# A change to a kernel

A Trainium2 kernel in raw Bass. Each change is traced through the code before it is run; then its result is given, and at the end why.

## The inputs

From the reference program:

~~~python
D_MODEL = 1024
BATCH = 1
SEQ = 256
DEPTH = 2
MIX_W = D_MODEL
GROUP_W = MIX_W // 2
N_EVEN = (DEPTH + 1) // 2
N_ODD = DEPTH // 2
RMS_EPS = 1e-6
D_FF = 2816
HG_HEADS = 4
HG_DK = GROUP_W // HG_HEADS
HG_DV = GROUP_W // HG_HEADS
HG_CHUNK = 32
SC_CH = GROUP_W
CONV_W = 3
ML_HEADS = 4
ML_DH = GROUP_W // ML_HEADS
ML_CHUNK = 64
MB_HEADS = 4
MB_DH = GROUP_W // MB_HEADS
MB_BLOCK = 256
MB_TOPK = 3
MB_QCHUNK = 64
ROPE_THETA = 500000.0
ROPE_DIM = MB_DH // 4
AB_IN = 4 * GROUP_W + 3 * SC_CH
CD_IN = 4 * GROUP_W + 2 * ML_HEADS + 3 * GROUP_W
kernel_name = "hybrid_hgrn2_shortconv_mlstm_moba_macaron"
_drawn_inputs = setup_inputs
def setup_inputs(seed: int = 0) -> dict:
    key = jax.random.key(seed)
    ks = jax.random.split(key, 17)
    def dense(k, shape, fan_in):
        return jax.random.normal(k, shape, jnp.float32) * fan_in ** -0.5
    def gain(k, shape):
        return 1.0 + 0.02 * jax.random.normal(k, shape, jnp.float32)
    gate_bias = jnp.stack([0.1 * jax.random.normal(ks[13], (N_ODD, ML_HEADS), jnp.float32),
                           jnp.linspace(3.0, 6.0, ML_HEADS, dtype=jnp.float32)[None, :]
                           + 0.1 * jax.random.normal(ks[14], (N_ODD, ML_HEADS), jnp.float32)], axis=1)
    return {
        "x": jax.random.normal(ks[0], (BATCH, SEQ, D_MODEL), jnp.float32),
        "ffn_norm": gain(ks[1], (DEPTH, 2, D_MODEL)),
        "ffn_w_in": dense(ks[2], (DEPTH, 2, D_MODEL, 2 * D_FF), D_MODEL),
        "ffn_w_out": dense(ks[3], (DEPTH, 2, D_FF, D_MODEL), D_FF),
        "mix_norm": gain(ks[4], (DEPTH, D_MODEL)),
        "ab_w_in": dense(ks[5], (N_EVEN, D_MODEL, AB_IN), D_MODEL),
        "ab_w_out": dense(ks[6], (N_EVEN, MIX_W, D_MODEL), MIX_W),
        "hgrn_lb_logits": 0.1 * jax.random.normal(ks[7], (DEPTH + 1, HG_HEADS * HG_DK), jnp.float32),
        "hgrn_out_norm": gain(ks[8], (N_EVEN, HG_HEADS, HG_DV)),
        "conv_w": dense(ks[9], (N_EVEN, CONV_W, SC_CH), CONV_W),
        "conv_b": 0.02 * jax.random.normal(ks[10], (N_EVEN, SC_CH), jnp.float32),
        "cd_w_in": dense(ks[11], (N_ODD, D_MODEL, CD_IN), D_MODEL),
        "cd_w_out": dense(ks[12], (N_ODD, MIX_W, D_MODEL), MIX_W),
        "mlstm_gate_bias": gate_bias,
        "mlstm_out_norm": gain(ks[15], (N_ODD, ML_HEADS, ML_DH)),
        "final_norm": gain(ks[16], (D_MODEL,)),
    }
def setup_inputs(seed=0):
    import zlib
    import numpy as np
    out = dict(_drawn_inputs(seed))
    spreads = {}
    factors = {'ffn_norm': 3.174,
     'hgrn_lb_logits': 8.0,
     'hgrn_out_norm': 7.911,
     'conv_b': 4.3,
     'mlstm_out_norm': 8.0,
     'final_norm': 2.861}
    for name, (base, spread) in spreads.items():
        noise = np.random.default_rng([zlib.crc32(name.encode()), seed]).standard_normal(out[name].shape)
        drawn = base * np.exp(spread * noise) if base else spread * noise
        out[name] = jnp.asarray(drawn.astype(out[name].dtype))
    for name, factor in factors.items():
        out[name] = (out[name] * factor).astype(out[name].dtype)
    return out
~~~

## The kernel

This version passes the check below. Parts that the changes do not touch are left out, as marked.

~~~python
from contextlib import ExitStack
import numpy as np
import concourse.bass as bass
from concourse import mybir
F32 = mybir.dt.float32
F32R = mybir.dt.float32r
BF16 = mybir.dt.bfloat16
ALU = mybir.AluOpType
ACT = mybir.ActivationFunctionType
AX = mybir.AxisListType
P = 128
D = 1024
S = 256
T = S // P
KD = D // P
F = 2816
G = 512
H = G // P
PAIR = 2 * P
SLOT = KD * PAIR
ITER = F // PAIR
RING = 3
# ... lines 23 to 28 stand in the diff
SLOTS = 12 * ITER + 2 * NMIX
# ... lines 30 to 35 stand in the diff
C_AT = {}
for _n, _w in CONST.items():
    C_AT[_n] = sum(CONST[m] for m in list(CONST)[:list(CONST).index(_n)])
N_CONST = sum(CONST.values())
# ... lines 40 to 65 left out
def build(nc, x, ffn_norm, ffn_w_in, ffn_w_out, mix_norm, ab_w_in, ab_w_out, hgrn_lb_logits, hgrn_out_norm,
          conv_w, conv_b, cd_w_in, cd_w_out, mlstm_gate_bias, mlstm_out_norm, final_norm, consts, out):
    ctx = ExitStack()
    with ctx:
        def sb(name, shape, dt=F32):
            return ctx.enter_context(nc.sbuf_tensor(name, shape, dt))
        def sem(name):
            return ctx.enter_context(nc.semaphore(name))
        raw = sb("raw", [P, RING, SLOT])
        w_hi = sb("w_hi", [P, RING, SLOT], F32R)
        w_lo = sb("w_lo", [P, RING, SLOT], F32R)
        xs = sb("xs", [P, T, D])
        xn = sb("xn", [P, T, D])
# ... lines 79 to 84 left out
        cst = sb("cst", [P, N_CONST])
        prow = sb("prow", [P, P])
        pcol = sb("pcol", [P, N_ROWS])
# ... lines 88 to 92 left out
        ch = ctx.enter_context(nc.psum_tensor("ch", [P, 4, 512], F32))
# ... lines 94 to 96 left out
        ident, ones = const("ident"), const("ones")
        eps_c, one_c = col[:, 0:1], col[:, 1:2]
        half_c, ssq, lnv, rstd = col[:, 63:64], col[:, 2:6], col[:, 6:8], col[:, 56:58]
        lb, oml = col[:, 8:12], col[:, 12:16]
        lbt, lbe = col[:, 16:20], col[:, 20:32]
        gcol = col[:, 32:40]
        nmax, rsum = col[:, 40:48], col[:, 48:56]
        def gain(at):
            return pcol[:, at:at + 1]
# ... lines 106 to 109 left out
        b_q = m4(7)
        b_kt = mix[:, 0, :].rearrange("p (h t d) -> p h t d", h=H, t=T)
        b_at = mix[:, 1, :].rearrange("p (h t d) -> p h t d", h=H, t=T)
        b_v = mix[:, 8, :].rearrange("p (t c) -> p t c", t=T)
        b_s = mix[:, 9:13, :].rearrange("p n c -> p (n c)")[:, 0:7 * G].rearrange("p (c h v) -> p c h v", c=7, h=H)
        b_g = m4(13)
        b_c, b_z = m4(14), mix[:, 2:4, :].rearrange("p n c -> p (n c)")[:, 0:H * (S + 2)].rearrange("p (h s) -> p h s", h=H)
        b_o, b_sq = xn[:, 0, :].rearrange("p (h s) -> p h s", h=H), xn[:, 1, :].rearrange("p (h s) -> p h s", h=H)
        b_u, b_bg, b_rs = m4(5), m4(4), m4(7)
# ... lines 119 to 127 left out
        c_rn = m4(11)
        row = mix[0:H, 11:13, :].rearrange("p n c -> p (n c)").rearrange("p (n s) -> p n s", s=S)
        slot_in = [sem(f"slot_in{r}") for r in range(RING)]
# ... lines 131 to 136 stand in the diff
        lb_sub, lb_exp = sem("lb_sub"), sem("lb_exp")
        dve, actq = sem("dve_order"), sem("act_order")
        x_ready = sem("x_ready")
        ssq_ready = sem("ssq_ready")
        rstd_ready = sem("rstd_ready")
        pool_order = sem("pool_order")
        xn_ready = sem("xn_ready")
        tp_ready = sem("tp_ready")
        xt_ready, xh_ready, xl_ready = sem("xt_ready"), sem("xh_ready"), sem("xl_ready")
        gate_ready, up_ready, gate_silu = sem("gate_ready"), sem("up_ready"), sem("gate_silu")
        hid, hid_hi, hid_lo = sem("hid"), sem("hid_hi"), sem("hid_lo")
        acc_done = sem("acc_done")
        chunk, chunk_out = sem("chunk"), sem("chunk_out")
        y_f, y_h, y_l = sem("y_f"), sem("y_h"), sem("y_l")
        f_ready, lf_ready, b_ready, e_ready, kd_ready, q_ready = (sem(n) for n in ("f_ready", "lf_ready", "b_ready", "e_ready", "kd_ready", "q_ready"))
        hg_at, hg_ev, hg_ds, hg_s, hg_o, hg_oc, hg_ss, hg_rs = (sem(n) for n in ("hg_at", "hg_ev", "hg_ds", "hg_s", "hg_o", "hg_oc", "hg_ss", "hg_rs"))
        gt_mm, gt_na, gt_ln, gt_rows, gt_tp, gt_col, gt_bc, gt_pre, gt_dt = (sem(n) for n in ("gt_mm", "gt_na", "gt_ln", "gt_rows", "gt_tp", "gt_col", "gt_bc", "gt_pre", "gt_dt"))
        mb_rot, mb_cos, mb_qk, mb_s, mb_sm, mb_p, mb_pn, mb_pt, mb_ptc, mb_o = (sem(n) for n in ("mb_rot", "mb_cos", "mb_qk", "mb_s", "mb_sm", "mb_p", "mb_pn", "mb_pt", "mb_ptc", "mb_o"))
        ml_s, ml_w, ml_n, ml_h, ml_sq, ml_ss, ml_ar, ml_rs = (sem(n) for n in ("ml_s", "ml_w", "ml_n", "ml_h", "ml_sq", "ml_ss", "ml_ar", "ml_rs"))
        y_out, out_done = sem("y_out"), sem("out_done")
        def slot3(t, r):
# ... lines 158 to 170 stand in the diff
                sp.dma_start(dst, src).then_inc(slot_in[pos], 16)
            def ffn(f, at):
                win, wout = ffn_w_in[f // 2, f % 2], ffn_w_out[f // 2, f % 2]
                def step(i, first=False):
                    n = FFN_BASE[f] + 3 * i
                    for kind in range(2):
                        load(kind, n + kind, slot3(raw, kind),
                             win[:, bass.ds(kind * F + i * PAIR, PAIR)].rearrange("(k p) n -> p k n", p=P), first)
                    load(2, n + 2, slot2(raw, 2),
# ... lines 180 to 185 stand in the diff
                win, wout = (ab_w_in, cd_w_in)[m][0], (ab_w_out, cd_w_out)[m][0]
                for s in range(14):
                    g, half = (AB_COLS, CD_COLS)[m][s]
                    c0 = g * G + half * PAIR + (2 * H if m == 1 and g >= 4 else 0)
                    n = MIX_BASE[m] + s
                    load(n % RING, n, slot3(raw, n % RING), win[:, c0:c0 + PAIR].rearrange("(k p) n -> p k n", p=P))
# ... lines 192 to 200 left out
            for t in range(T):
                sp.wait_ge(y_out, t + 1)
                sp.dma_start(out[0, t * P:(t + 1) * P, :], xn[:, t, :]).then_inc(out_done, 16)
            sp.wait_ge(out_done, 16 * T)
        @block.gpsimd
        def _(pool):
            pool.memset(zb[:, :], 0.0).then_inc(setup, 1)
            pool.memset(eps_c, EPS).then_inc(setup, 1)
            pool.memset(one_c, 1.0).then_inc(setup, 1)
            pool.memset(half_c, -0.5).then_inc(setup, 1)
            pool.memset(wgate[:, :, :], 0.0).then_inc(setup, 1)
            pool.dma_start(fgain[:, :], final_norm.rearrange("(a n) -> a n", a=1).broadcast_to([P, D])).then_inc(fg_in, 16)
# ... lines 213 to 216 left out
                                   cd_w_in[0][:, 4 * G + H * j:4 * G + H * j + H].rearrange("(k p) n -> p k n", p=P)).then_inc(fg_in, 16)
                pool.dma_start(gbias[:, :], mlstm_gate_bias[0].rearrange("j h -> h j")).then_inc(fg_in, 16)
            for m in range(7):
# ... lines 220 to 233 stand in the diff
                        pool.tensor_tensor(buf[:, :, :], buf[:, :, :], cos, ALU.mult).then_inc(mb_cos, 1)
# ... lines 235 to 242 stand in the diff
                                (C_CW, conv_w[0].rearrange("w (h p) -> (w h) p", p=P)),
                                (C_CB, conv_b[0].rearrange("(h p) -> h p", p=P)),
                                (C_MLN, mlstm_out_norm[0]),
                                (C_LB, hgrn_lb_logits.rearrange("r (h p) -> (r h) p", p=P))):
                    ae.dma_start(prow[at:at + src.shape[0], :], src).then_inc(small_in, 16)
            order = [0]
            def own(ins):
                order[0] += 1
                ins.then_inc(actq, 1)
                ae.wait_ge(actq, order[0])
            def round_slot(pos, landed):
                ae.wait_ge(slot_in[pos], landed)
                ae.activation(w_hi[:, pos, :], raw[:, pos, :], ACT.Copy).then_inc(hi_done, 1)
# ... lines 256 to 259 left out
            def split_in(f, i, kind):
                n = FFN_BASE[f] + RING + kind
                ae.wait_ge((gate_ready, up_ready)[kind], 2 * ITER * f + 2 * i + 2)
                round_slot(n % RING, 16 * (n // RING + 1) + 16 * i)
            def norm(m):
                for t in range(T):
                    for half in range(2):
                        ae.wait_ge(x_ready, 4 * m + 2 * t + half + 1)
                        c = slice(512 * half, 512 * half + 512)
                        ins = ae.activation(xn[:, t, c], xs[:, t, c], ACT.Square, accum_out=ssq[:, 2 * t + half:2 * t + half + 1])
# ... lines 270 to 275 stand in the diff
                    ae.wait_ge(xt_ready, 4 * m + b + 1)
                    ae.activation(x_hi[sl], act[sl], ACT.Copy).then_inc(xh_ready, 1)
            def ffn(f):
                def step(i, last=False, f_first=False):
                    q0 = 2 * ITER * f + 2 * i
                    def hidden(j):
                        ae.wait_ge(hid, q0 + j + 1)
                        ae.activation(y_hi[:, j, :], act[:, j, :], ACT.Copy).then_inc(hid_hi, 1)
                    if not f_first:
                        split_out(f, i)
                    for j in range(2):
                        ae.wait_ge(gate_ready, q0 + j + 1)
                        ae.activation(f_sig[:, j, :], ch[:, 2 * j, 0:S], ACT.Silu).then_inc(gate_silu, 1)
                        if j == 0:
                            hidden(0)
                    if not last:
                        split_in(f, i, 0)
                    hidden(1)
                    if not last:
                        split_in(f, i, 1)
# ... lines 296 to 301 left out
            def after(m, s):
                if s < 0:
                    ae.wait_ge(out_used, OUT_MIX[m])
                elif s < 14:
                    ae.wait_ge(chunk, CHUNKS * m + 2 * s + 2)
                else:
                    ae.wait_ge(out_used, OUT_MIX[m] + s - 13)
                n = MIX_BASE[m] + s + RING
                round_slot(n % RING, 16 * (n // RING + 1))
            def chunks(m, s, *moves):
                for j in range(2):
                    c = 2 * s + j
                    ae.wait_ge(chunk, CHUNKS * m + c + 1)
                    src = ch[:, c % 4, 0:S]
                    for k, (dst, func, scale) in enumerate(moves):
                        ins = ae.activation(dst(j), src, func, scale=scale)
                    ins.then_inc(chunk_out, 1)
                after(m, s)
            def y_split(parts):
                for k0, k1, count in parts:
                    ae.wait_ge(y_f, count)
                    ae.activation(y_hi[:, k0:k1, :], act[:, k0:k1, :], ACT.Copy).then_inc(y_h, 1)
            def mixer_ab():
# ... lines 325 to 359 stand in the diff
                for s in (14, 15, 16):
                    after(0, s)
            def mixer_cd():
                after(1, -1)
# ... lines 364 to 371 left out
                for h in range(H):
# ... lines 373 to 375 left out
                    ae.activation(c_dt[:, h, S:384], c_dt[:, h, S:384], ACT.Exp, bias=gcol[:, H + h:H + h + 1]).then_inc(gt_dt, 1)
# ... lines 377 to 386 left out
                for h in range(H):
                    ae.wait_ge(ml_ar, h + 1)
                    own(ae.activation(c_rn[:, h, :], c_rn[:, h, :], ACT.Ln))
                    ae.activation(c_rn[:, h, :], c_rn[:, h, :], ACT.Exp, scale=-0.5).then_inc(ml_rs, 1)
# ... lines 391 to 402 left out
                for h in range(H):
                    ae.wait_ge(mb_pt, h + 1)
                    ae.activation(c_pt[:, h, :], ch[:, h, 0:384], ACT.Copy).then_inc(mb_ptc, 1)
                after(1, 14)
                for p in range(2):
                    for h in (2 * p, 2 * p + 1):
                        ae.wait_ge(mb_o, h + 1)
                        ae.activation(act[:, 4 + h, :], ch[:, h, 0:S], ACT.Copy).then_inc(y_f, 1)
                    y_split([(4 + 2 * p, 6 + 2 * p, 7 + 2 * p)])
# ... lines 412 to 427 stand in the diff
                elif kind == "ab":
                    mixer_ab()
# ... lines 430 to 433 left out
        def _(v):
            order = [0]
            def own(ins):
                order[0] += 1
                ins.then_inc(dve, 1)
                v.wait_ge(dve, order[0])
            def rest(n, pos, wait_used=True):
                v.wait_ge(hi_done, n + 1)
                v.tensor_tensor(w_lo[:, pos, :], raw[:, pos, :], w_hi[:, pos, :].bitcast(F32), ALU.subtract).then_inc(lo_done, 1)
            def residual(m, scale, t):
                if m:
                    v.wait_ge(acc_done, 2 * (m - 1) + t + 1)
                    for half in range(2):
                        dst = xs[:, t, 512 * half:512 * half + 512]
                        v.scalar_tensor_tensor(out=dst, in0=acc[:, 2 * t + half, :], scalar=scale, in1=dst, op0=ALU.mult, op1=ALU.add).then_inc(x_ready, 1)
            def norm(m, gains, scale):
# ... lines 450 to 456 stand in the diff
                    g = pcol[:, gains + 4 * half:gains + 4 * half + 4].unsqueeze(2).broadcast_to([P, 4, P])
                    v.tensor_tensor(act[:, 4 * half:4 * half + 4, t * P:(t + 1) * P],
                                    ch[:, b, :].rearrange("p (k s) -> p k s", k=4), g, ALU.mult).then_inc(xt_ready, 1)
                def low(b):
# ... lines 461 to 463 left out
                    v.tensor_tensor(x_lo[sl], act[sl], x_hi[sl].bitcast(F32), ALU.subtract).then_inc(xl_ready, 1)
                residual(m, scale, 0)
# ... lines 466 to 471 stand in the diff
                low(1)
                gained(2)
# ... lines 474 to 481 stand in the diff
                        v.wait_ge(gate_silu, q0 + j + 1)
                        v.wait_ge(up_ready, q0 + j + 1)
                        v.tensor_tensor(act[:, j, :], ch[:, 2 * j + 1, 0:S], f_sig[:, j, :], ALU.mult).then_inc(hid, 1)
                        v.wait_ge(hid_hi, q0 + j + 1)
                        v.tensor_tensor(y_lo[:, j, :], act[:, j, :], y_hi[:, j, :].bitcast(F32), ALU.subtract).then_inc(hid_lo, 1)
# ... lines 487 to 505 stand in the diff
            def sigmoid(buf):
                own(v.tensor_scalar(buf, buf, 1.0, None, ALU.add))
                own(v.reciprocal(buf, buf))
            def y_rest(parts):
                for k0, k1, count in parts:
                    v.wait_ge(y_h, count)
                    v.tensor_tensor(y_lo[:, k0:k1, :], act[:, k0:k1, :], y_hi[:, k0:k1, :].bitcast(F32), ALU.subtract).then_inc(y_l, 1)
            def mixer_ab():
                def forget(p):
                    h = slice(2 * p, 2 * p + 2)
                    v.wait_ge(chunk_out, 2 * p + 2)
                    own(v.tensor_scalar(b_f[:, h, :], b_f[:, h, :], 0.5, 0.5, ALU.mult, ALU.add))
                    for a in (2 * p, 2 * p + 1):
                        v.tensor_scalar(b_f[:, a, :], b_f[:, a, :], oml[:, a:a + 1], lb[:, a:a + 1], ALU.mult, ALU.add).then_inc(dve, 1)
                    order[0] += 2
                    v.wait_ge(dve, order[0])
                    v.tensor_scalar(b_kc[:, h, :], b_f[:, h, :], -1.0, 1.0, ALU.mult, ALU.add).then_inc(f_ready, 1)
                def cumulate(p):
# ... lines 524 to 530 left out
                    for a in (2 * p, 2 * p + 1):
                        bb = b_b[:, a, :].rearrange("p (c s) -> p c s", s=HGC)
                        ins = v.tensor_tensor(b_lf[:, a, :].rearrange("p (c s) -> p c s", s=HGC),
                                              bb[:, :, HGC - 1:HGC].broadcast_to([P, S // HGC, HGC]), bb, ALU.subtract)
                    ins.then_inc(b_ready, 1)
                def keys(p):
                    h = slice(2 * p, 2 * p + 2)
                    v.wait_ge(e_ready, p + 1)
                    own(v.tensor_tensor(b_kd[:, h, :], b_kc[:, h, :], b_b[:, h, :], ALU.mult))
# ... lines 540 to 546 stand in the diff
                    for c in range(4 * t, min(4 * t + 4, 7)):
                        for h in range(H):
                            src = acc[:, c % 4, h * P:(h + 1) * P]
                            if c == 0:
                                ins = v.tensor_copy(b_s[:, 0, h, :], src)
                            else:
                                ins = v.scalar_tensor_tensor(out=b_s[:, c, h, :], in0=b_s[:, c - 1, h, :],
                                                             scalar=b_eb[:, h, c * HGC + HGC - 1:c * HGC + HGC], in1=src, op0=ALU.mult, op1=ALU.add)
                            ins.then_inc(dve, 1)
# ... lines 556 to 589 stand in the diff
                            ins = v.tensor_scalar(b_c[:, h, :], b_z[:, h, 2:S + 2], gain(C_CW + 2 * H + h), gain(C_CB + h), ALU.mult, ALU.add)
                        else:
                            ins = v.scalar_tensor_tensor(out=b_c[:, h, :], in0=b_z[:, h, w:S + w], scalar=gain(C_CW + w * H + h), in1=b_c[:, h, :], op0=ALU.mult, op1=ALU.add)
# ... lines 593 to 610 stand in the diff
                v.wait_ge(gt_mm, 1)
                v.wait_ge(fg_in, 64)
                v.tensor_scalar(row[:, 0, :], acc[0:H, 0, 0:S], gbias[:, 0:1], None, ALU.add)
                own(v.tensor_scalar(row[:, 1, :], acc[32:32 + H, 0, 0:S], gbias[:, 1:2], None, ALU.add))
                v.scalar_tensor_tensor(out=row[:, 2, :], in0=row[:, 1, :], scalar=-1.0, in1=row[:, 1, :], op0=ALU.mult, op1=ALU.min).then_inc(gt_na, 1)
# ... lines 616 to 624 left out
                v.tensor_tensor(row[:, 7, :], row[:, 6, :], row[:, 4, :], ALU.subtract).then_inc(gt_rows, 1)
                v.tensor_scalar(c_oe[:, :, :], c_oe[:, :, :], 0.5, 0.5, ALU.mult, ALU.add).then_inc(dve, 1)
# ... lines 627 to 631 left out
                for h in range(H):
                    v.wait_ge(gt_bc, h + 1)
                    v.tensor_tensor(c_dt[:, h, 0:S], acc[:, h, 0:S], const("m_ji")[:, 0:S], ALU.add)
                    v.tensor_tensor(c_dt[:, h, S:384], acc[:, h, P:S], const("m_ji")[:, S:384], ALU.add).then_inc(gt_pre, 1)
                for s in (4, 5, 6):
                    after(1, s)
                for h in range(H):
                    v.wait_ge(ml_s, h + 1)
                    v.wait_ge(gt_dt, h + 1)
                    v.tensor_tensor(c_dt[:, h, :], acc[:, h, 0:384], c_dt[:, h, :], ALU.mult).then_inc(ml_w, 1)
# ... lines 642 to 654 left out
                for h in range(H):
                    v.wait_ge(ml_rs, h + 1)
                    own(v.scalar_tensor_tensor(out=c_h[:, h, :], in0=c_h[:, h, :], scalar=gain(C_MLN + h), in1=c_rn[:, h, :], op0=ALU.mult, op1=ALU.mult))
                    ins = v.tensor_tensor(act[:, h, :], c_h[:, h, :], c_oe[:, h, :], ALU.mult)
                    if h % 2:
                        ins.then_inc(y_f, 1)
                sin = const("sin").unsqueeze(1).broadcast_to([P, 2, S])
                def rotary(n, buf):
                    for half in range(2):
                        v.wait_ge(mb_rot, 2 * n + half + 1)
                        ins = v.tensor_tensor(c_rs[:, n, 512 * half:512 * half + 512].rearrange("p (h s) -> p h s", h=2),
# ... lines 666 to 670 left out
                    v.tensor_tensor(buf[:, :, :], buf[:, :, :], c_rs[:, n, :].rearrange("p (h s) -> p h s", h=H), ALU.add).then_inc(mb_qk, 1)
# ... lines 672 to 678 left out
                for h in range(H):
# ... lines 680 to 683 left out
                    v.tensor_scalar(nmax[:, 2 * h:2 * h + 2], nmax[:, 2 * h:2 * h + 2], -(P ** -0.5), None, ALU.mult).then_inc(mb_sm, 1)
                for h in range(H):
                    v.wait_ge(mb_p, h + 1)
                    own(v.reciprocal(rsum[:, 2 * h:2 * h + 2], rsum[:, 2 * h:2 * h + 2]))
                    v.tensor_scalar(c_p[:, h, 0:P], c_p[:, h, 0:P], rsum[:, 2 * h:2 * h + 1], None, ALU.mult)
                    v.tensor_scalar(c_p[:, h, P:384], c_p[:, h, P:384], rsum[:, 2 * h + 1:2 * h + 2], None, ALU.mult).then_inc(mb_pn, 1)
# ... lines 690 to 715 stand in the diff
            for kind, f in PHASES:
                norm(m, gains[m], scale)
                m += 1
                if kind == "ffn":
                    ffn(f)
# ... lines 721 to 724 left out
                scale = 0.5 if kind == "ffn" else 1.0
            for t in range(T):
                residual(6, scale, t)
            v.wait_ge(fg_in, 64)
# ... lines 729 to 735 stand in the diff
            def three(dst, l_hi, l_lo, r_hi, r_lo, start, stop):
                pe.matmul(dst, l_hi, r_hi, start=start, stop=False, skip_group_check=True)
                pe.matmul(dst, l_hi, r_lo, start=False, stop=False, skip_group_check=True)
                return pe.matmul(dst, l_lo, r_hi, start=False, stop=stop, skip_group_check=True)
            def channels(dst, pos, j, first=None):
                c = slice(j * P, (j + 1) * P)
                for t in ((None,) if first is None else range(T)):
                    i = slice(0, S) if t is None else slice(t * P, (t + 1) * P)
                    if t is not None:
                        pe.wait_ge(xl_ready, 4 * first + 2 * t + 2)
# ... lines 746 to 764 left out
            def norm(m):
                for t in range(T):
                    pe.wait_ge(xn_ready, 2 * m + t + 1)
# ... lines 768 to 771 left out
            def ffn(f, m):
                def step(i, last=False, first=None):
                    q0 = 2 * ITER * f + 2 * i
                    n0 = FFN_BASE[f] + 3 * i
                    for j in range(2):
                        if j == 0:
                            pe.wait_ge(lo_done, n0 + 1)
                        channels(ch[:, 2 * j, 0:S], 0, j, first if j == 0 else None).then_inc(gate_ready, 1)
                        if j == 0:
                            pe.wait_ge(lo_done, n0 + 2)
                        channels(ch[:, 2 * j + 1, 0:S], 1, j).then_inc(up_ready, 1)
                    pe.wait_ge(lo_done, n0 + 3)
                    for j in range(2):
                        pe.wait_ge(hid_lo, q0 + j + 1)
                        ins = project(2, [(j, j)], False, last and j == 1)
                    if not last:
                        ins.then_inc(out_used, 1)
# ... lines 789 to 794 left out
            def slot(m, s, first=None):
                n = MIX_BASE[m] + s
                pe.wait_ge(lo_done, n + 1)
                for j in range(2):
                    c = 2 * s + j
                    if c >= 4:
                        pe.wait_ge(chunk_out, CHUNKS * m + c - 3)
                    dst = ch[:, c % 4, 0:S]
                    if s in TOK[m]:
                        ins = tokens(dst, n % RING, j)
                    else:
                        ins = channels(dst, n % RING, j, first if c == 0 else None)
                    ins.then_inc(chunk, 1)
            def out_slot(m, s, y_count):
                n = MIX_BASE[m] + 14 + s
                pe.wait_ge(lo_done, n + 1)
                pe.wait_ge(y_l, y_count)
                k0 = (AB_ROWS, CD_ROWS)[m][s]
                ins = project(n % RING, [(0, k0), (1, k0 + 1)], s == 0, s == 3)
# ... lines 814 to 820 stand in the diff
                for h in range(H):
                    for t in range(T):
                        pe.transpose(acc[:, h, t * P:(t + 1) * P], b_kc[:, h, t * P:(t + 1) * P], ident)
                    for t in range(T):
# ... lines 825 to 843 stand in the diff
                        pe.matmul(acc[:, h, t * P:(t + 1) * P], b_v[:, t, h * P:(h + 1) * P], b_at[:, h, t, :], start=True, stop=False, skip_group_check=True)
                        for c in range(max(4 * t, 1), 4 * t + 4):
# ... lines 846 to 857 stand in the diff
            def mixer_cd():
                slot(1, 0, 4)
# ... lines 860 to 877 left out
                pe.wait_ge(chunk_out, CHUNKS + 12)
# ... lines 879 to 883 left out
                pe.wait_ge(chunk_out, CHUNKS + 16)
# ... lines 885 to 896 left out
                def rotate(n, buf, moved):
                    for half in range(2):
                        pe.wait_ge(chunk_out, CHUNKS + moved + 2 * half)
# ... lines 900 to 912 left out
                pe.wait_ge(chunk_out, 2 * CHUNKS)
# ... lines 914 to 919 left out
                for h in range(H):
                    pe.wait_ge(mb_ptc, h + 1)
                    g = slice(h * P, (h + 1) * P)
                    pe.matmul(ch[:, h, 0:S], c_v[:, 0, g], c_pt[:, h, 0:S], start=True, stop=False, skip_group_check=True)
# ... lines 924 to 933 stand in the diff
                norm(m)
                if kind == "ffn":
                    if m:
                        pe.wait_ge(x_ready, 4 * m + 4)
                m += 1
# ... lines 939 to 944 stand in the diff
_INS = ["x", "ffn_norm", "ffn_w_in", "ffn_w_out", "mix_norm", "ab_w_in", "ab_w_out", "hgrn_lb_logits", "hgrn_out_norm",
        "conv_w", "conv_b", "cd_w_in", "cd_w_out", "mlstm_gate_bias", "mlstm_out_norm", "final_norm"]
# ... lines 947 to 957 left out
~~~

## The check

Each version is built for the chip and then run in the instruction-level simulator with its race detector on. The run must end, and the outputs must be finite and agree with the reference within bounds. A version can fail by a data race, a semaphore race, a deadlock, NaN or inf, wrong values, a read of memory that it has not written, or a refusal by the build. The simulator fills memory that was never written with NaN and refuses most reads of bytes that still belong to an earlier tile.

## Change 1, to the kernel above

~~~diff
--- before.py
+++ after.py
@@ -23,6 +23,7 @@
 NMIX = 18
 HGC = 32
 EPS = 1e-6
+ROOT_D = 32.0
 MASKED = -1e30
 FFN_BASE = [0, 3 * ITER + NMIX, 6 * ITER + NMIX, 9 * ITER + 2 * NMIX]
 MIX_BASE = [3 * ITER, 9 * ITER + NMIX]
@@ -30,6 +31,7 @@
 OUT_FFN = [0, ITER + 2, 2 * ITER + 1, 3 * ITER + 3]
 OUT_MIX = [ITER - 1, 3 * ITER]
 PHASES = [("ffn", 0), ("ab", 0), ("ffn", 1), ("ffn", 2), ("cd", 1), ("ffn", 3)]
+FIRST_SLOT = [(FFN_BASE if kind == "ffn" else MIX_BASE)[f] for kind, f in PHASES]
 CHUNKS = 28
 C_FFN, C_MIX, C_HGN, C_CW, C_CB, C_MLN, C_LB, N_ROWS = 0, 32, 48, 52, 64, 68, 72, 84
 CONST = dict(ident=128, ones=128, m_ij=384, m_ji=384, bd=128, reset=256, cos=256, sin=256, rot=128, sel=512)
@@ -131,6 +133,7 @@
         hi_done = sem("hi_done")
         lo_done = sem("lo_done")
         out_used = sem("out_used")
+        ident_in = sem("ident_in")
         small_in, x_in, const_in, fg_in = sem("small_in"), sem("x_in"), sem("const_in"), sem("fg_in")
         setup = sem("setup")
         prow_t, pcol_done = sem("prow_t"), sem("pcol_done")
@@ -158,13 +161,15 @@
             return t[:, r, :].rearrange("p (k n) -> p k n", k=KD)
         def slot2(t, r):
             return t[:, r, :].rearrange("p (r n) -> p r n", r=2)
-        AB_COLS = [(1, 0), (1, 1), (0, 0), (0, 1), (3, 0), (3, 1), (2, 0), (2, 1), (5, 0), (5, 1), (6, 0), (6, 1), (4, 0), (4, 1)]
+        AB_COLS = [(1, 0), (1, 1), (2, 0), (2, 1), (0, 0), (0, 1), (3, 0), (3, 1), (5, 0), (5, 1), (6, 0), (6, 1), (4, 0), (4, 1)]
         CD_COLS = [(3, 0), (3, 1), (0, 0), (0, 1), (1, 0), (1, 1), (2, 0), (2, 1), (4, 0), (4, 1), (5, 0), (5, 1), (6, 0), (6, 1)]
         AB_ROWS, CD_ROWS = [0, 2, 4, 6], [0, 2, 4, 6]
-        TOK = (6, 7), (6, 7, 12, 13)
+        TOK = (2, 3), (6, 7, 12, 13)
         block = ctx.enter_context(nc.Block())
         @block.sync
         def _(sp):
+            for t in range(T):
+                sp.dma_start(xs[:, t, :], x[0, t * P:(t + 1) * P, :]).then_inc(x_in, 16)
             def load(pos, n, dst, src, first=False):
                 if not first:
                     sp.wait_ge(lo_done, n - (RING - 1))
@@ -180,6 +185,7 @@
                          wout[bass.ds(i * PAIR, PAIR), :].rearrange("(r p) n -> p r n", p=P), first)
                 if f == 0:
                     step(0, True)
+                    sp.dma_start(cst[:, P:N_CONST], consts[:, P:N_CONST]).then_inc(const_in, 16)
                 with sp.Fori(1 if f == 0 else 0, ITER) as i:
                     step(i)
             def mixer(m):
@@ -220,14 +226,11 @@
                 for t in range(T):
                     n = 2 * m + t
                     pool.wait_ge(ssq_ready, n + 1)
-                    pool.tensor_tensor(lnv[:, t:t + 1], ssq[:, 2 * t:2 * t + 1], ssq[:, 2 * t + 1:2 * t + 2], ALU.add).then_inc(pool_order, 1)
-                    pool.wait_ge(pool_order, 3 * n + 1)
-                    pool.tensor_scalar(lnv[:, t:t + 1], lnv[:, t:t + 1], 1.0 / D, EPS, ALU.mult, ALU.add).then_inc(pool_order, 1)
-                    pool.wait_ge(pool_order, 3 * n + 2)
-                    pool.tensor_tensor(rstd[:, t:t + 1], lnv[:, t:t + 1], half_c, ALU.pow).then_inc(pool_order, 1)
-                    pool.wait_ge(pool_order, 3 * n + 3)
-                    pool.sem_inc(rstd_ready, 1)
+                    pool.tensor_scalar(lnv[:, t:t + 1], ssq[:, 2 * t:2 * t + 1], ssq[:, 2 * t + 1:2 * t + 2], EPS * D, ALU.add, ALU.add).then_inc(pool_order, 1)
+                    pool.wait_ge(pool_order, n + 1)
+                    pool.tensor_tensor(rstd[:, t:t + 1], lnv[:, t:t + 1], half_c, ALU.pow).then_inc(rstd_ready, 1)
                 if m == 4:
+                    pool.wait_ge(const_in, 16)
                     cos = const("cos").unsqueeze(1).broadcast_to([P, H, S])
                     for n, buf in enumerate((c_q, c_k)):
                         pool.wait_ge(mb_rot, 2 * n + 2)
@@ -235,8 +238,7 @@
         @block.scalar
         def _(ae):
             def loads():
-                ae.dma_start(xs[:, :, :], x[0].rearrange("(t p) d -> p t d", p=P)).then_inc(x_in, 16)
-                ae.dma_start(cst[:, :], consts).then_inc(const_in, 16)
+                ae.dma_start(cst[:, 0:P], consts[:, 0:P]).then_inc(ident_in, 16)
                 for at, src in ((C_FFN, ffn_norm.rearrange("l j (k p) -> (l j k) p", p=P)),
                                 (C_MIX, mix_norm.rearrange("l (k p) -> (l k) p", p=P)),
                                 (C_HGN, hgrn_out_norm[0]),
@@ -270,6 +272,8 @@
                     ins.then_inc(ssq_ready, 1)
                 if m == 6:
                     return
+                if m == 0:
+                    round_slot(0, 16)
                 for b in range(4):
                     t, half = b // 2, b % 2
                     sl = (slice(None), slice(4 * half, 4 * half + 4), slice(t * P, (t + 1) * P))
@@ -325,35 +329,39 @@
                 after(0, -1)
                 for s in (0, 1):
                     chunks(0, s, (lambda j: b_f[:, 2 * s + j, :], ACT.Tanh, 0.5))
-                for s in (2, 3):
-                    chunks(0, s, (lambda j: b_q[:, 2 * s - 4 + j, :], ACT.Silu, 1.0))
-                for s in (4, 5):
-                    chunks(0, s, (lambda j: b_g[:, 2 * s - 8 + j, :], ACT.Silu, 1.0))
                 ae.preload_act_table_set("natural_log_exp_and_others")
+                ae.wait_ge(lb_sub, 1)
+                ae.activation(lbe, lbe, ACT.Exp).then_inc(lb_exp, 1)
                 for p in range(2):
                     ae.wait_ge(f_ready, p + 1)
                     ae.activation(b_lf[:, 2 * p:2 * p + 2, :], b_f[:, 2 * p:2 * p + 2, :], ACT.Ln).then_inc(lf_ready, 1)
+                chunks(0, 2, (lambda j: b_v[:, j, 0:PAIR], ACT.Copy, 1.0))
                 for p in range(2):
                     h = slice(2 * p, 2 * p + 2)
                     ae.wait_ge(b_ready, p + 1)
                     ae.activation(b_lf[:, h, :], b_lf[:, h, :], ACT.Exp)
                     own(ae.activation(b_eb[:, h, :], b_b[:, h, :], ACT.Exp))
                     ae.activation(b_b[:, h, :], b_b[:, h, :], ACT.Exp, scale=-1.0).then_inc(e_ready, 1)
+                chunks(0, 3, (lambda j: b_v[:, j, PAIR:2 * PAIR], ACT.Copy, 1.0))
+                ae.preload_act_table_set("silu_and_others")
+                for s in (4, 5):
+                    chunks(0, s, (lambda j: b_q[:, 2 * s - 8 + j, :], ACT.Silu, 1.0))
                 for s in (6, 7):
-                    chunks(0, s, (lambda j: b_v[:, j, (s - 6) * PAIR:(s - 5) * PAIR], ACT.Copy, 1.0))
+                    chunks(0, s, (lambda j: b_g[:, 2 * s - 12 + j, :], ACT.Silu, 1.0))
+                ae.preload_act_table_set("natural_log_exp_and_others")
                 for s in (8, 9):
                     chunks(0, s, (lambda j: b_c[:, 2 * s - 16 + j, :], ACT.Copy, 1.0))
-                chunks(0, 10, (lambda j: b_u[:, j, :], ACT.Copy, 1.0))
                 for h in range(H):
                     ae.wait_ge(hg_o, h + 1)
                     ae.activation(b_o[:, h, :], acc[:, h, 0:S], ACT.Copy)
                     ae.activation(b_sq[:, h, :], acc[:, h, 0:S], ACT.Square).then_inc(hg_oc, 1)
-                chunks(0, 11, (lambda j: b_u[:, 2 + j, :], ACT.Copy, 1.0))
+                chunks(0, 10, (lambda j: b_u[:, j, :], ACT.Copy, 1.0))
                 for h in range(H):
                     ae.wait_ge(hg_ss, h + 1)
                     own(ae.activation(b_rs[:, h, :], acc[:, h, 0:S], ACT.Ln, bias=eps_c, scale=1.0 / P))
                     ae.activation(b_rs[:, h, :], b_rs[:, h, :], ACT.Exp, scale=-0.5).then_inc(hg_rs, 1)
                 ae.preload_act_table_set("silu_and_others")
+                chunks(0, 11, (lambda j: b_u[:, 2 + j, :], ACT.Copy, 1.0))
                 for s in (12, 13):
                     chunks(0, s, (lambda j: b_bg[:, 2 * s - 24 + j, :], ACT.Copy, 1.0))
                     y_split(([(0, 4, 1), (4, 6, 2)], [(6, 8, 3)])[s - 12])
@@ -412,16 +420,14 @@
                 for s in (15, 16):
                     after(1, s)
             loads()
-            ae.preload_act_table_set("natural_log_exp_and_others")
+            ae.preload_act_table_set("silu_and_others")
             ae.wait_ge(setup, 4)
-            for n in range(RING):
-                round_slot(n, 16)
-            ae.wait_ge(lb_sub, 1)
-            ae.activation(lbe, lbe, ACT.Exp).then_inc(lb_exp, 1)
-            ae.preload_act_table_set("silu_and_others")
             m = 0
             for kind, f in PHASES:
                 norm(m)
+                if m == 0:
+                    for n in range(1, RING):
+                        round_slot(n, 16)
                 m += 1
                 if kind == "ffn":
                     ffn(f)
@@ -450,7 +456,7 @@
                 def scaled(t):
                     v.wait_ge(rstd_ready, 2 * m + t + 1)
                     v.wait_ge(x_ready, 4 * m + 2 * t + 2)
-                    v.tensor_scalar(xn[:, t, :], xs[:, t, :], rstd[:, t:t + 1], None, ALU.mult).then_inc(xn_ready, 1)
+                    v.tensor_scalar(xn[:, t, :], xs[:, t, :], rstd[:, t:t + 1], ROOT_D, ALU.mult, ALU.mult).then_inc(xn_ready, 1)
                 def gained(b):
                     t, half = b // 2, b % 2
                     v.wait_ge(tp_ready, 4 * m + b + 1)
@@ -466,6 +472,8 @@
                 residual(m, scale, 1)
                 scaled(0)
                 scaled(1)
+                if m == 0:
+                    rest(0, 0)
                 gained(0)
                 gained(1)
                 low(0)
@@ -474,8 +482,12 @@
                 gained(3)
                 low(2)
                 low(3)
+                n = FIRST_SLOT[m] + 1
+                rest(n, n % RING)
+                if m == 0:
+                    rest(2, 2)
             def ffn(f):
-                def step(i, last=False, f_first=False):
+                def step(i, last=False, late=False, f_first=False):
                     q0 = 2 * ITER * f + 2 * i
                     n0 = FFN_BASE[f] + 3 * i
                     def hidden(j):
@@ -487,19 +499,16 @@
                     if not f_first:
                         rest(n0 + 2, 2)
                     hidden(0)
+                    hidden(1)
                     if not last:
                         rest(n0 + 3, 0)
-                    hidden(1)
-                    if not last:
-                        rest(n0 + 4, 1)
-                first = 0
+                        if not late:
+                            rest(n0 + 4, 1)
                 if f == 0:
                     step(0, f_first=True)
-                    first = 1
-                with v.Fori(first, ITER - 1 if f == 3 else ITER) as i:
+                with v.Fori(1 if f == 0 else 0, ITER - 1) as i:
                     step(i)
-                if f == 3:
-                    step(ITER - 1, last=True)
+                step(ITER - 1, last=(f == 3), late=True)
             def after(m, s):
                 n = MIX_BASE[m] + s + RING
                 rest(n, n % RING)
@@ -540,7 +549,7 @@
                     v.tensor_tensor(b_kc[:, h, :], b_kc[:, h, :], b_lf[:, h, :], ALU.mult).then_inc(kd_ready, 1)
                 def queries(p):
                     h = slice(2 * p, 2 * p + 2)
-                    v.wait_ge(chunk_out, 8)
+                    v.wait_ge(chunk_out, 10 + 2 * p)
                     v.tensor_tensor(b_q[:, h, :], b_q[:, h, :], b_eb[:, h, :], ALU.mult).then_inc(q_ready, 1)
                 def states(t):
                     v.wait_ge(hg_ds, t + 1)
@@ -556,34 +565,48 @@
                         order[0] += H
                         v.wait_ge(dve, order[0])
                     v.sem_inc(hg_s, 1)
+                def heads():
+                    for h in range(H):
+                        v.wait_ge(hg_rs, h + 1)
+                        own(v.scalar_tensor_tensor(out=b_o[:, h, :], in0=b_o[:, h, :], scalar=gain(C_HGN + h), in1=b_rs[:, h, :], op0=ALU.mult, op1=ALU.mult))
+                        ins = v.tensor_tensor(act[:, h, :], b_o[:, h, :], b_g[:, h, :], ALU.mult)
+                    ins.then_inc(y_f, 1)
+                lower_bound()
+                v.wait_ge(const_in, 16)
                 after(0, -1)
                 forget(0)
                 after(0, 0)
                 forget(1)
-                for s in range(1, 6):
-                    after(0, s)
+                after(0, 1)
                 for p in range(2):
                     cumulate(p)
-                after(0, 6)
+                after(0, 2)
                 for p in range(2):
                     keys(p)
-                    queries(p)
-                after(0, 7)
+                after(0, 3)
+                after(0, 4)
+                queries(0)
+                after(0, 5)
+                queries(1)
+                after(0, 6)
                 for h in range(H):
                     v.wait_ge(hg_at, h + 1)
                     v.tensor_copy(b_kt[:, h, :, :], acc[:, h, 0:S].rearrange("p (t d) -> p t d", t=T))
                     v.tensor_tensor(b_at[:, h, :, :], acc[:, h, S:2 * S].rearrange("p (t d) -> p t d", t=T),
                                     const("bd").unsqueeze(1).broadcast_to([P, T, P]), ALU.mult).then_inc(hg_ev, 1)
+                after(0, 7)
+                states(0)
                 after(0, 8)
-                states(0)
+                states(1)
                 after(0, 9)
-                states(1)
                 own(v.memset(b_z[:, :, 0:2], 0.0))
                 for p in range(2):
                     after(0, 10 + p)
                     h = slice(2 * p, 2 * p + 2)
                     v.wait_ge(chunk_out, 22 + 2 * p)
                     own(v.tensor_tensor(b_z[:, h, 2:S + 2], b_c[:, h, :], b_u[:, h, :], ALU.mult))
+                    if p == 0:
+                        heads()
                 for w in (2, 1, 0):
                     for h in range(H):
                         if w == 2:
@@ -593,18 +616,13 @@
                         ins.then_inc(dve, 1)
                     order[0] += H
                     v.wait_ge(dve, order[0])
-                for h in range(H):
-                    v.wait_ge(hg_rs, h + 1)
-                    own(v.scalar_tensor_tensor(out=b_o[:, h, :], in0=b_o[:, h, :], scalar=gain(C_HGN + h), in1=b_rs[:, h, :], op0=ALU.mult, op1=ALU.mult))
-                    ins = v.tensor_tensor(act[:, h, :], b_o[:, h, :], b_g[:, h, :], ALU.mult)
-                ins.then_inc(y_f, 1)
                 for p in range(2):
                     h = slice(2 * p, 2 * p + 2)
                     v.wait_ge(chunk_out, 26 + 2 * p)
                     v.tensor_tensor(act[:, 4 + 2 * p:6 + 2 * p, :], b_c[:, h, :], b_bg[:, h, :], ALU.mult).then_inc(y_f, 1)
                     y_rest(([(0, 4, 1), (4, 6, 2)], [(6, 8, 3)])[p])
                     after(0, 12 + p)
-                for s in (14, 15, 16):
+                for s in (14, 15):
                     after(0, s)
             def mixer_cd():
                 after(1, -1)
@@ -690,26 +708,24 @@
                 after(1, 13)
                 after(1, 14)
                 y_rest([(4, 6, 6), (6, 8, 7)])
-                for s in (15, 16):
-                    after(1, s)
-            for n in range(RING):
-                rest(n, n)
+                after(1, 15)
+            v.wait_ge(x_in, 16 * T)
+            v.sem_inc(x_ready, 4)
             v.wait_ge(prow_t, 1)
-            v.tensor_copy(pcol[:, :], ch[:, 0, 0:N_ROWS]).then_inc(pcol_done, 1)
+            v.tensor_copy(pcol[:, :], ch[:, 2, 0:N_ROWS]).then_inc(pcol_done, 1)
             v.wait_ge(pcol_done, 1)
-            rows = pcol[:, C_LB:C_LB + 12].rearrange("p (r h) -> p r h", r=3)
-            own(v.tensor_tensor(lbt, rows[:, 0, :], rows[:, 1, :], ALU.max))
-            own(v.tensor_tensor(lbt, lbt, rows[:, 2, :], ALU.max))
-            e = lbe.rearrange("p (r h) -> p r h", r=3)
-            v.tensor_tensor(e, rows, lbt.unsqueeze(1).broadcast_to([P, 3, H]), ALU.subtract).then_inc(lb_sub, 1)
-            v.wait_ge(lb_exp, 1)
-            own(v.tensor_tensor(lbt, e[:, 0, :], e[:, 1, :], ALU.add))
-            own(v.tensor_tensor(lbt, lbt, e[:, 2, :], ALU.add))
-            own(v.reciprocal(lbt, lbt))
-            own(v.tensor_tensor(lb, e[:, 0, :], lbt, ALU.mult))
-            own(v.tensor_scalar(oml, lb, -1.0, 1.0, ALU.mult, ALU.add))
-            v.wait_ge(x_in, 16)
-            v.sem_inc(x_ready, 4)
+            def lower_bound():
+                rows = pcol[:, C_LB:C_LB + 12].rearrange("p (r h) -> p r h", r=3)
+                own(v.tensor_tensor(lbt, rows[:, 0, :], rows[:, 1, :], ALU.max))
+                own(v.tensor_tensor(lbt, lbt, rows[:, 2, :], ALU.max))
+                e = lbe.rearrange("p (r h) -> p r h", r=3)
+                v.tensor_tensor(e, rows, lbt.unsqueeze(1).broadcast_to([P, 3, H]), ALU.subtract).then_inc(lb_sub, 1)
+                v.wait_ge(lb_exp, 1)
+                own(v.tensor_tensor(lbt, e[:, 0, :], e[:, 1, :], ALU.add))
+                own(v.tensor_tensor(lbt, lbt, e[:, 2, :], ALU.add))
+                own(v.reciprocal(lbt, lbt))
+                own(v.tensor_tensor(lb, e[:, 0, :], lbt, ALU.mult))
+                own(v.tensor_scalar(oml, lb, -1.0, 1.0, ALU.mult, ALU.add))
             scale = 1.0
             gains = [0, C_MIX, 8, 16, C_MIX + 8, 24]
             m = 0
@@ -729,7 +745,7 @@
             for t in range(T):
                 v.wait_ge(rstd_ready, 2 * 6 + t + 1)
                 v.wait_ge(x_ready, 4 * 6 + 2 * t + 2)
-                own(v.tensor_scalar(xn[:, t, :], xs[:, t, :], rstd[:, t:t + 1], None, ALU.mult))
+                own(v.tensor_scalar(xn[:, t, :], xs[:, t, :], rstd[:, t:t + 1], ROOT_D, ALU.mult, ALU.mult))
                 v.tensor_tensor(xn[:, t, :], xn[:, t, :], fgain[:, :], ALU.mult).then_inc(y_out, 1)
         @block.tensor
         def _(pe):
@@ -814,7 +830,7 @@
                 if s < 3:
                     ins.then_inc(out_used, 1)
             def mixer_ab():
-                for s in range(8):
+                for s in range(7):
                     slot(0, s, 1)
                 pe.wait_ge(kd_ready, 2)
                 pe.wait_ge(q_ready, 2)
@@ -825,19 +841,19 @@
                         c = slice(t * P, (t + 1) * P)
                         ins = pe.matmul(acc[:, h, S + t * P:S + (t + 1) * P], b_kd[:, h, c], b_q[:, h, c], start=True, stop=True)
                     ins.then_inc(hg_at, 1)
-                slot(0, 8)
+                slot(0, 7)
                 pe.wait_ge(hg_ev, H)
-                pe.wait_ge(chunk_out, 16)
+                pe.wait_ge(chunk_out, 8)
                 for t in range(T):
                     if t:
-                        slot(0, 9)
+                        slot(0, 8)
                         pe.wait_ge(hg_s, 1)
                     for c in range(4 if t == 0 else 3):
                         r = slice(HGC * c, HGC * (c + 1))
                         for h in range(H):
                             ins = pe.matmul(acc[:, c, h * P:(h + 1) * P], b_kt[r, h, t, :], b_v[r, t, h * P:(h + 1) * P], start=True, stop=True)
                     ins.then_inc(hg_ds, 1)
-                slot(0, 10)
+                slot(0, 9)
                 pe.wait_ge(hg_s, 2)
                 for h in range(H):
                     for t in range(T):
@@ -846,12 +862,12 @@
                             s = slice(c * HGC, (c + 1) * HGC)
                             ins = pe.matmul(acc[:, h, s], b_s[:, c - 1, h, :], b_q[:, h, s], start=False, stop=(c == 4 * t + 3), skip_group_check=True)
                     ins.then_inc(hg_o, 1)
-                slot(0, 11)
+                slot(0, 10)
                 for h in range(H):
                     pe.wait_ge(hg_oc, h + 1)
                     pe.matmul(acc[:, h, 0:S], ones, b_sq[:, h, :], start=True, stop=True).then_inc(hg_ss, 1)
-                slot(0, 12)
-                slot(0, 13)
+                for s in (11, 12, 13):
+                    slot(0, s)
                 pe.wait_ge(hg_rs, H)
                 for s, count in enumerate((1, 1, 2, 3)):
                     out_slot(0, s, count)
@@ -924,10 +940,10 @@
                     pe.matmul(ch[:, h, P:S], c_v[:, 1, g], c_pt[:, h, S:384], start=False, stop=True, skip_group_check=True).then_inc(mb_o, 1)
                 for s, count in ((1, 5), (2, 6), (3, 7)):
                     out_slot(1, s, count)
-            pe.wait_ge(const_in, 16)
+            pe.wait_ge(ident_in, 16)
             pe.wait_ge(small_in, 7 * 16)
             pe.wait_ge(setup, 5)
-            pe.transpose(ch[:, 0, 0:N_ROWS], prow[0:N_ROWS, :], ident[0:N_ROWS, 0:N_ROWS]).then_inc(prow_t, 1)
+            pe.transpose(ch[:, 2, 0:N_ROWS], prow[0:N_ROWS, :], ident[0:N_ROWS, 0:N_ROWS]).then_inc(prow_t, 1)
             pe.wait_ge(pcol_done, 1)
             m = 0
             for kind, f in PHASES:
@@ -939,6 +955,7 @@
                 if kind == "ffn":
                     ffn(f, m)
                 elif kind == "ab":
+                    pe.wait_ge(const_in, 16)
                     mixer_ab()
                 else:
                     mixer_cd()
~~~

### Trace

1. The hunks, in order.
 - Constants: `ROOT_D = 32.0`, `FIRST_SLOT` = [0, 33, 51, 84, 117, 135], semaphore `ident_in`.
 - `AB_COLS` and `TOK`: v columns move to slots 2,3, q to 4,5, output gate to 6,7.
 - SP: x loaded by two DMAs on `x_in`; the rest of `cst` loaded after the first FFN step.
 - Pool: rstd from one tensor_scalar and one pow; `pool_order` counts once per tile; a `const_in` wait at m 4.
 - ScalarE: identity DMA, rounding of slots 0..2 around norm(0), `lbe` Exp and the chunks of `mixer_ab` reordered.
 - VectorE: `ROOT_D`, `rest` moved into `norm`, `late` steps, `lower_bound`, `heads` and a reordered `mixer_ab`.
 - TensorE: `mixer_ab` shifted by one slot, startup transpose to `ch` bank 2, `ident_in` and `const_in` waits.

2. Startup loads. Can a reader of `xs` pass early with two DMAs on one semaphore? The Trainium skill's DMA page warns that a partial count says nothing about which bytes landed. The only printed wait is `v.wait_ge(x_in, 16 * T)` = 32, the complete sum, followed by `v.sem_inc(x_ready, 4)`. ScalarE waits on `x_ready`. That is sound.

3. Constants. `cst[:, 0:P]` is exactly `ident` (width 128, first in `CONST`). TensorE waits `ident_in` before its first transpose. "ones" is read in mixers, after TensorE's `const_in` wait at "ab". VectorE waits `const_in` before `after(0, -1)`, so before "bd". Pool waits before "cos". `lower_bound` reads only `pcol`, `lbt`, `lbe`. The startup transpose writes `ch[:, 2, ...]` and the copy reads the same bank; `pcol_done` holds TensorE before any later write. Closed.

4. Norm arithmetic. Old: (sum/D + EPS)^-0.5. New: 32·(sum + EPS·1024)^-0.5, which is the same since 32² = 1024. Both consumers, `scaled` and the final loop, multiply by `ROOT_D`. Pool count: tile n increments `pool_order` to n+1 and waits n+1. The pow now increments `rstd_ready` itself, on completion. Does the next norm overwrite `lnv` while pow reads it? The next `ssq_ready` for that column follows `x_ready`, which follows VectorE's use of `rstd_ready`. Operands are SBUF, one pointer scalar plus an fp32 immediate. Closed.

5. Slot bookkeeping at startup. ScalarE rounds 0 inside norm(0) before the x_hi copies, then 1 and 2. VectorE runs `rest(0, 0)` after `scaled(1)`, waiting `hi_done` 1, which depends only on `ssq` and `slot_in[0]`. After `low(3)` it does `rest(1, 1)` and `rest(2, 2)`, waiting 2 and 3. ScalarE reaches those after the fourth `xt_ready`, already given. `lo_done` counts 1, 2, 3 in slot order.

6. FFN steps. Step 0 of f 0 gives slots 3, 4. Middle step i 5: `n0` 15, `rest` 17, 18, 19. Last, i 10, `late`: `rest` 32 and 33; then norm(1) does FIRST_SLOT[1]+1 = 34. f 1 ends with 84 and norm(3) does 85; f 2 ends with 117 and norm(4) does 118. `after(0, 15)` gives 51 and norm(2) does 52; `after(1, 15)` gives 135 and norm(5) does 136. No gap or duplicate; every n % 3 is 1 in norm. f 3's last step skips both.

7. Could the moved `hidden(1)` deadlock? ScalarE's `hidden(1)` follows `split_in(f, i, 0)`, needing `gate_ready` q0+2 and the load of n0+3. That load waits `lo_done` n0+1, reached earlier. VectorE's `hid` for j 1 needs only gate and up. No cycle. The postponed `rest` of 34 holds up only load 37 (`lo_done` 35) and TensorE's slot 34 wait.

8. `mixer_ab` beginning. Does `lower_bound` waiting `lb_exp` block ScalarE's chunks 0 and 1? Those need slots 33, 34 (`lo_done` 35, given by norm(1)), and c 0..3 wait no `chunk_out`. ScalarE's `after(0, 1)` rounds 37, whose load waits `lo_done` 35. It then meets `lb_sub`, which VectorE increments before its wait. `lower_bound` is bound in the enclosing function before the PHASES loop calls `mixer_ab`. Closed.

9. Middle. Slot s needs `after(0, s-3)`. f_ready → Ln → `cumulate` → b_ready → Exp → `keys`: ScalarE's chunk 2 stands between Ln and Exp and needs slot 35, supplied before `forget(0)`. `queries(p)` waits 10 and 12; q is chunks 8..11 (slots 4, 5, indices 0..3), so the counts match. TensorE does slots 0..6, then kd/q. Slot 6 needs `after(0, 3)` and, for c 13, `chunk_out` 10. VectorE's `after(0, 6)` needs only slot 6, before the attention. Slot 7 comes before `hg_ev`, and VectorE's `after(0, 7)` after it. The v wait `chunk_out` 8 covers chunks 4..7, which are slots 2, 3.

10. End. `states(0)` follows `after(0, 7)`; TensorE issues slot 8 before `hg_s` 1 and slot 9 before `hg_s` 2. ScalarE's chunk 9 precedes `hg_o`; slot 10 precedes `hg_ss`; chunk 10 precedes the Ln. `heads` waits `hg_rs` after `chunk_out` 22, and those are before chunk 11. Slot 11 needs `after(0, 8)`, already run. out slots need `after(0, 11..14)`; 15 gives FFN slot 51. `y_f` order is heads 1, pairs 2 and 3, agreeing with `y_split`. Closed.

11. Memory reuse in the mixer. `b_rs` and `b_q` share `m4(7)`. Does Ln write `b_rs` while TensorE reads `b_q`? All hg_o matmuls precede hg_ss in TensorE's program order, and the page on TensorE says matmuls complete in program order; `hg_ss` gates the write. `acc` bank h is rewritten by hg_ss only after `hg_oc` h+1, and by the projection after `hg_rs` H. `hg_ev` H and `hg_s` gate the other reuses. ScalarE reads bank h while TensorE writes another. `b_v` is now written earlier, at chunks 2,3, into `mix` row 8. The homes of `b_f`, `b_lf` and the rest are in lines left out. The old order wrote `b_v` unordered against `keys`' reads, so an alias there would have raced already. `b_f` is finished by `f_ready` and Ln before chunk 2.

12. `act[:, 0:4]` in `heads` is written earlier, but its last norm readers finished before `low(3)`. Slots 11..13 read `x_hi`/`x_lo`. `b_o`, in `xn`, is read before the next norm's Square, which follows the projection.

13. Weighing. No fault follows from any step. The riskiest new access is `rest` moved out of the FFN step into `norm`, closed by `n = FIRST_SLOT[m] + 1` continuing `lo_done` without a gap. What remains is hidden aliasing of mixer rows and unseen builder checks. The forecast is a pass.

Verdict before the run: it passes the check (chance of passing: 86 in 100).

### Result

The version passed the check.

## Why change 1 passed

A near version read memory that it had not written, or went out of bounds:

~~~text
RuntimeError: Attempt to read data for sbuf tensor w_lo (id: 8) accessed memory that's uninitialized
~~~

From that version to this one:

~~~diff
--- before.py
+++ after.py
@@ -32,4 +32,5 @@
 OUT_MIX = [ITER - 1, 3 * ITER]
 PHASES = [("ffn", 0), ("ab", 0), ("ffn", 1), ("ffn", 2), ("cd", 1), ("ffn", 3)]
+FIRST_SLOT = [(FFN_BASE if kind == "ffn" else MIX_BASE)[f] for kind, f in PHASES]
 CHUNKS = 28
 C_FFN, C_MIX, C_HGN, C_CW, C_CB, C_MLN, C_LB, N_ROWS = 0, 32, 48, 52, 64, 68, 72, 84
@@ -472,4 +473,6 @@
                 scaled(0)
                 scaled(1)
+                if m == 0:
+                    rest(0, 0)
                 gained(0)
                 gained(1)
@@ -480,5 +483,5 @@
                 low(2)
                 low(3)
-                n = 1 if m == 0 else (0, *MIX_BASE, *FFN_BASE)[(0, 1, 4, 5, 2, 6)[m]] + 1
+                n = FIRST_SLOT[m] + 1
                 rest(n, n % RING)
                 if m == 0:
~~~

The easiest place to break is the start-up split of slot 0. The old loop `for n in range(RING):` / `rest(n, n)` is gone, and three new calls must take its place. ScalarE still writes `w_hi` for slot 0, now by `round_slot(0, 16)` inside norm 0, and slots 1 and 2 after it. On VectorE, `rest(0, 0)` under `if m == 0:` keeps the kernel right. It writes `w_lo` slot 0 and makes `lo_done` 1; `rest(n, n % RING)` with n = 1 and `rest(2, 2)` then make it 2 and 3.

The deciding rule is in the code: `lo_done` is a count and names no slot. `pe.wait_ge(lo_done, n0 + 1)` with n0 = 0 is met by any one increment.

The near version lacked `rest(0, 0)`. Its other differing line was not the fault: the old tuple gives 1, 34, 52, 85, 118, 136, exactly the values of `FIRST_SLOT[m] + 1`. Slot 1's `rest` therefore met the wait meant for slot 0. The message names `w_lo` as uninitialized; the reader is likely the first `channels(ch[:, 2 * j, 0:S], 0, j, ...)`, at slot 0.

On a chip. No chip run of this version is shown, and a pass in the simulator leaves that open.

The trace in hindsight. The forecast was right. Step 5 decided it: "`lo_done` counts 1, 2, 3 in slot order", with `rest(0, 0)` first. Step 13 ranked the `rest` moved into `norm` as riskiest and took `n = FIRST_SLOT[m] + 1` as what closes it, but the near version's run broke on the missing `rest(0, 0)`, with the same six values of n.

Step 3 is false in "`lower_bound` reads only `pcol`, `lbt`, `lbe`": it also reads `lb`, which it has just written, to form `oml`.

Step 7 is false in "`hid` for j 1 needs only gate and up": `hid` waits `gate_silu` and `up_ready`, so ScalarE's Silu stands between. The Silu for j 1 precedes `split_in(f, i, 0)`, so no cycle follows.

Step 11 rested on left-out lines for the rows shared with `b_v`; the pass settles that for the simulator only. Its sentence that the old order wrote `b_v` unordered against `keys`' reads holds for slot 7's half alone: in the old order VectorE ran `after(0, 6)` before `keys`, and ScalarE rounds that slot only after slot 6's copies into `b_v`.

To carry over. When a start-up loop that fills ring slots is broken up and its calls are moved, list the slots that the new calls write as well as the counter's total, because a later slot's increment can meet the wait meant for a slot that nobody wrote.
